# A change to a kernel

A Trainium2 kernel in Tile. Each change is traced through the code before it is run; then its result is given, and at the end why.

## The inputs

From the reference program:

~~~python
D_MODEL = 1024
BATCH = 1
SEQ = 512
DEPTH = 1
DEC_BATCH = 1
DEC_SEQ = 2048
PAST_LEN = 128
N_HEADS = 8
QK_NOPE = 64
QK_ROPE = 32
V_DIM = 64
Q_RANK = 256
KV_RANK = 128
ATTN_W = N_HEADS * V_DIM
Q_BLOCK = 128
ROPE_THETA = 10000.0
SSM_W = D_MODEL // 2
SSM_GROUP = 16
SSM_GROUPS = SSM_W // SSM_GROUP
SSM_STATE = 64
N_DIR = 2
DT_MIN = 1e-3
DT_MAX = 1e-1
IN_W = Q_RANK + KV_RANK + QK_ROPE + SSM_W
MIX_W = ATTN_W + SSM_W
D_FF = 4 * D_MODEL
EPS = 1e-6
kernel_name = "hymba_s5_mla_encoder"
_first_inputs = setup_inputs
_narrow_inputs = setup_inputs
~~~

The reference program's inputs, by name, type and shape:

~~~text
x_prompt: float32 [1, 512, 1024]
x_sample: float32 [1, 2048, 1024]
norm1_g: float32 [1, 1024]
w_in: float32 [1, 1024, 928]
q_norm_g: float32 [1, 256]
w_uq: float32 [1, 256, 768]
kv_norm_g: float32 [1, 128]
w_ukv: float32 [1, 128, 1024]
lam_re: float32 [1, 2, 32, 64]
lam_im: float32 [1, 2, 32, 64]
log_dt: float32 [1, 2, 32]
b_re: float32 [1, 2, 32, 64, 16]
b_im: float32 [1, 2, 32, 64, 16]
c_re: float32 [1, 2, 32, 16, 64]
c_im: float32 [1, 2, 32, 16, 64]
d_skip: float32 [1, 512]
w_glu: float32 [1, 512, 512]
b_glu: float32 [1, 512]
attn_out_g: float32 [1, 512]
ssm_out_g: float32 [1, 512]
w_out: float32 [1, 1024, 1024]
norm2_g: float32 [1, 1024]
w_mlp1: float32 [1, 1024, 4096]
w_mlp2: float32 [1, 4096, 1024]
final_g: float32 [1024]
~~~

## The kernel

This version passes the check below. Parts that the changes do not touch are left out, as marked.

~~~python
from contextlib import ExitStack
import numpy as np
import concourse.bass as bass
import concourse.tile as tile
from concourse import mybir
F32 = mybir.dt.float32
F32R = mybir.dt.float32r
AF = mybir.ActivationFunctionType
ALU = mybir.AluOpType
AX = mybir.AxisListType
PSUM = bass.MemoryType.PSUM
D = 1024
TP, TS = 512, 2048
T = TP + TS
NB = T // 512
H = 8
G = 32
EPS = 1e-6
SCALE = 1.0 / float(np.sqrt(96.0))
NJ = 322
FF = 4096
NG = 2
ENG = mybir.EngineType
ATT_COST = 1.2
PRE_COST = 1.28
WAIT = 7
DVE_SUM = (2, 4)
POOL_X = ()
GLU_AT = 20
GLU_LAG = 0.0
QB = 1
SPARE = True
PT = 2
MX = 3
HB = 10
SSM_COST = 6.5
V_AT = 6
UR = 3
QR = 2
E_STT = False
N2, N3 = 10, 6
K_AT = 2
S0, S1 = 5, 30
PREP_AT = 11.0
GLU_COST = 2.6
R_COST = 5.2
Q_COST = 1.0
FX, FU, FM = True, True, True
X_POOL = False
QK_COST = 0.87
ES = 16
EW = [w for w in (8, 16, 32, 64, 128, 256) if w >= ES]
SLOT = 0.5
SSM_P = 9.8
QKV = [("k", 0), ("q", 4), ("v", 0), ("q", 5), ("k", 1), ("v", 1), ("q", 0), ("k", 2), ("v", 2), ("q", 1),
       ("k", 3), ("v", 3), ("q", 2), ("q", 3)]
UH = 10
QO = 2
QP = 3
CX = 4
CB = 1
A1_COST = 5.2
DEC_SB = True
SPY = 1
MANUAL = (ENG.PE, ENG.Activation, ENG.DVE, ENG.Pool, ENG.SP)
def order(n):
    return np.arange(n).reshape(n // 8, 8).T.reshape(-1)
def result(gen):
    while True:
        try:
            next(gen)
        except StopIteration as e:
            return e.value
def paced(state):
    while state:
        s = min(state, key=lambda s: s[:2])
        try:
            r = next(s[2])
        except StopIteration:
            state.remove(s)
            continue
        s[0] += r
        yield r
class Later:
    def __init__(self):
        self.due = []
    def __bool__(self):
        return bool(self.due)
    def add(self, n, f):
        while len(self.due) < n:
            self.due.append([])
        self.due[n - 1].append(f)
    def step(self):
        for f in self.due.pop(0) if self.due else ():
            f()
class Weights:
    DMA, HI, LO = 6, 4, 3
    def __init__(self, build, pool, raw_pool, srcs):
        self.build, self.pool, self.raw_pool, self.srcs = build, pool, raw_pool, srcs
        self.raw, self.tiles = {}, {}
        self.n = [0, 0, 0]
        self.clock = self.used = 0
    def load(self, upto):
        while self.n[0] < min(upto, len(self.srcs)):
            raw = self.raw_pool.tile([128, 4, 128], F32, tag="wr", name="wr")
            self.build.dma(raw, self.srcs[self.n[0]][0])
            self.raw[self.n[0]] = raw
            self.n[0] += 1
    def cast(self, upto):
        while self.n[1] < min(upto, len(self.srcs)):
            i = self.n[1]
            self.load(i + 1)
            wh = self.pool.tile([128, 4, 128], F32R, tag="wh", name="wh")
            wl = self.pool.tile([128, 4, 128], F32R, tag="wl", name="wl")
            self.build.hi(wh, self.raw[i])
            self.tiles[i] = (wh, wl)
            self.n[1] += 1
    def rest(self, upto):
        while self.n[2] < min(upto, len(self.srcs)):
            i = self.n[2]
            self.cast(i + 1)
            wh, wl = self.tiles[i]
            self.build.lo(wl, self.raw.pop(i), wh, self.srcs[i][1])
            self.n[2] += 1
    def tick(self):
        c = self.clock
        if c % 1 == 0:
            self.rest(int(c) + self.LO)
        else:
            self.cast(int(c) + self.HI)
            self.load(int(c) + self.DMA)
        self.clock += 0.5
    def take(self):
        self.rest(self.used + 1)
        self.used += 1
        return self.tiles.pop(self.used - 1)
class Build:
    def __init__(self, tc, ins, outs):
        self.tc, self.nc, self.i, self.o = tc, tc.nc, ins, outs
        self.spare = None
    def dma(self, out, in_):
        self.nc.sync.dma_start(out=out, in_=in_)
    def hi(self, out, in_, **kw):
        self.nc.scalar.activation(out, in_, AF.Copy, **kw)
    def lo(self, out, in_, hi, eng=None):
        (eng or self.nc.vector).tensor_tensor(out, in_, hi.bitcast(F32), ALU.subtract)
    def mm3(self, ps, wh, wl, xh, xl, start=True, stop=True):
        mm = self.nc.tensor.matmul
        mm(ps, wh, xh, start=start, stop=False)
        mm(ps, wh, xl, start=False, stop=False)
        mm(ps, wl, xh, start=False, stop=stop)
    def pool(self, es, side, name, bufs, psum=False):
        kw = {"space": PSUM} if psum else {}
        return es.enter_context(self.tc.tile_pool(name=name, bufs=bufs, side=side, **kw))
    def constants(self, pool):
        nc = self.nc
        self.ones = pool.tile([128, 128], F32, name="ones")
        nc.vector.memset(self.ones, 1.0)
        self.ident = pool.tile([128, 128], F32, name="ident")
        self.dma(self.ident, self.i["ident"])
        self.mhalf = pool.tile([128, 1], F32, name="mhalf")
        nc.vector.memset(self.mhalf, -0.5)
        self.gains = pool.tile([128, 36], F32, name="gains")
# ... lines 164 to 168 left out
    def rstd(self, sq, dim, ps_pool, sp, ptag, keep=None, by=None):
        nc = self.nc
        n = sq.shape[-1] // 128
        st = ps_pool.tile([128, n], F32, tag=ptag, name="stat")
        for j in range(n):
            nc.tensor.matmul(st[:, j:j + 1], sq[:, 128 * j:128 * j + 128], self.ones[:, 0:1], start=True, stop=True)
        c = sp.tile([128, n], F32, tag="stcol", name="stcol") if keep is None else keep
# ... lines 176 to 187 left out
        r = ps_pool.tile([128, 128 * n], F32, tag=ptag, name="rstd")
# ... lines 189 to 192 left out
    def load_w(self, pool, raw_pool, name, nk, cols, step, gains=None, between=None):
        wh = pool.tile([128, nk, cols], F32R, name=name + "h")
        wl = pool.tile([128, nk, cols], F32R, name=name + "l")
        for k in range(0, nk, step):
            raw = raw_pool.tile([128, step, cols], F32, tag="wraw", name="wraw")
# ... lines 198 to 210 left out
    def ssum(self, x, n, sp, tag):
        nc = self.nc
        w = x.shape[-1]
        sq = sp.tile([128, n, w], F32, tag=tag, name=tag)
        for k in range(n):
            nc.scalar.activation(sq[:, k], x[:, k], AF.Square)
        m = n
        while m > 1:
            m //= 2
            nc.gpsimd.tensor_tensor(sq[:, 0:m], sq[:, 0:m], sq[:, m:2 * m], ALU.add)
        return sq[:, 0]
    def project_u(self, es):
        nc = self.nc
        S = "right"
        wp = self.pool(es, S, "uw", 1)
# ... lines 226 to 233 left out
        def split_x(k):
            h_ = xp.tile([128, 512], F32R, tag="xh", name="xh")
            l_ = xp.tile([128, 512], F32R, tag="xl", name="xl")
            self.hi(h_, x[:, k])
            self.lo(l_, x[:, k], h_)
            xh.append(h_)
            xl.append(l_)
        def first_x(k):
            self.dma(x[:, k], self.i["xT"][:, k, 0:512])
            split_x(k)
        x = xr.tile([128, 8, 512], F32, tag="x", name="x")
        wh, wl = self.load_w(wp, rp, "w_u", 8, 512, 1, self.g1, first_x)
        yield 0.0
        for b in range(NB):
            if b:
                x = xr.tile([128, 8, 512], F32, tag="x", name="x")
# ... lines 250 to 254 left out
            acc = sp.tile([128, 512], F32, tag="acc", name="acc", bufs=2)
            add = nc.vector if b in DVE_SUM else nc.gpsimd
            for k in range(8):
                sq = acc if k == 0 else sp.tile([128, 512], F32, tag="sq", name="sq", bufs=4)
# ... lines 259 to 262 left out
            rs = sp.tile([128, 512], F32, tag="rs", name="rs", bufs=2)
            nc.scalar.activation(rs, r, AF.Copy)
            self.dma(self.rs1[b:b + 1], rs[0:1])
            for ms in ((0, 1), (2, 3)):
                todo = [(m, pm.tile([128, 512], F32, tag="mm", name="mm")) for m in ms]
# ... lines 268 to 271 left out
                for m, ps in todo:
                    o = op.tile([128, 512], F32, tag="o", name="o")
# ... lines 274 to 276 left out
    def store_u(self, m, t0, o):
        n = o.shape[1]
        if t0 < TP:
            d, j = self.uT[m][:, t0 // 64:(t0 + n) // 64, 0:64], 64
        else:
            d, j = self.uT[m][:, (t0 - TP) // 256:(t0 - TP + n) // 256, 64:320], 256
        self.dma(d, o.rearrange("p (t j) -> p t j", j=j))
    def project_qkv(self, es):
        nc = self.nc
        S = "right"
        wp = self.pool(es, S, "qw", 1)
# ... lines 288 to 291 left out
        with ExitStack() as es_c:
# ... lines 293 to 299 left out
            def load_x(n):
                if n < 2 * NB:
                    xs[n] = []
                    for k in range(0, 8, 2):
                        x = xr.tile([128, 2, 256], F32, tag="x", name="x")
                        self.dma(x, self.i["xT"][:, k:k + 2, 256 * n:256 * n + 256])
                        xs[n] += [x[:, 0], x[:, 1]]
            def latents(b):
                later = Later()
                rs = cp.tile([128, 512], F32, tag="rs", name="rs")
                self.dma(rs, self.rs1[b:b + 1].to_broadcast([128, 512]))
                for n in (2 * b, 2 * b + 1):
                    t0 = 256 * (n % 2)
                    x, xh, xl = xs.pop(n), [], []
                    for k in range(8):
                        h_ = xp.tile([128, 256], F32R, tag="xh", name="xh")
                        l_ = xp.tile([128, 256], F32R, tag="xl", name="xl")
# ... lines 317 to 324 left out
                    for m in (2, 0, 1, 3):
                        mm = 64 if m == 3 else 128
                        ps = pm.tile([128, 512], F32, tag="mm", name="mm")[0:mm, 0:256]
# ... lines 328 to 333 left out
                        if n == 2 * b:
# ... lines 335 to 338 left out
                            c[b][m] = sp.tile([128, 512], F32, tag=f"c{m}", name=f"c{m}", bufs=2 if m == 3 else 1)
                        def out(m=m, mm=mm, ps=ps, t0=t0):
                            d = c[b][m][0:mm, t0:t0 + 256]
                            if m < 3:
                                self.hi(d, ps)
                            else:
                                nc.vector.tensor_tensor(d, ps, rs[0:mm, t0:t0 + 256], ALU.mult)
                        later.add(1, out)
                while later:
                    later.step()
                    yield 0.4
            load_x(0)
# ... lines 351 to 356 left out
    def qkv(self, b, c, normed, sp, op, pm, weights):
        nc = self.nc
        V, S, GP = nc.vector, nc.scalar, nc.gpsimd
        kvh, kvl, uqh, uql = weights
        cols = lambda m: slice(m * 128, (m + 1) * 128)
        later = Later()
        c = c.pop(b)
        def step(cost):
            later.step()
            return cost
        tok = slice(b * 512, (b + 1) * 512)
        cq_t = sp.tile([128, 512], F32, tag="cos", name="cos")
        sn_t = sp.tile([128, 512], F32, tag="sin", name="sin")
        sk_t = sp.tile([64, 512], F32, tag="sik", name="sik")
# ... lines 371 to 373 left out
        tmp = lambda n: sp.tile([128, 512], F32, tag=f"r{n}", name=f"r{n}")
# ... lines 375 to 380 left out
        for n, (ks, gains, dim) in enumerate((((2,), self.gkv, 128), ((0, 1), self.gq, 256))):
# ... lines 382 to 389 left out
            for j, k in enumerate(ks):
                ch = sp.tile([128, 512], F32R, tag=f"ch{k}", name=f"ch{k}")
                cl = sp.tile([128, 512], F32R, tag=f"cl{k}", name=f"cl{k}")
                V.scalar_tensor_tensor(c[k], c[k], gains[:, j:j + 1], r, ALU.mult, ALU.mult)
                split[k] = ch, cl
                later.add(1, lambda ch=ch, k=k: self.hi(ch, c[k]))
                later.add(2, lambda cl=cl, ch=ch, k=k: self.lo(cl, c[k], ch))
                yield step(0.8)
        for _ in range(3):
            yield step(0.6)
        normed[0] = b
        (ckh, ckl), cq = split[2], [split[0], split[1]]
        turn = [0]
        def put(ps, tile_, h_, l_, view, store):
            turn[0] += 1
            if turn[0] % PT:
                later.add(1, lambda: self.hi(h_, view(ps)))
                later.add(2, lambda: self.lo(l_, view(ps), h_))
            else:
                o = op.tile([128, 512], F32, tag="ev", name="ev")
                later.add(1, lambda: S.activation(o, ps, AF.Copy))
                later.add(1, lambda: self.hi(h_, view(o)))
                later.add(2, lambda: self.lo(l_, view(o), h_, GP))
            later.add(4, lambda: store(tile_.bitcast(F32)))
        def put_rows(ps, store, n=128):
            o = op.tile([n, 2, 512], F32R, tag="qk", name="qk")
            put(ps, o, o[:, 0], o[:, 1], lambda x: x, store)
        kr = c[3]
        t1, t2 = tmp(0)[0:32], tmp(1)[0:32]
        ko = op.tile([32, 2, 512], F32R, tag="ro", name="kro", bufs=1)
        V.tensor_tensor(t1, kr[0:32], cq_t[0:32], ALU.mult)
        V.tensor_tensor(t2, kr[32:64], sk_t[32:64], ALU.mult)
        V.tensor_tensor(t1, t1, t2, ALU.add)
        later.add(1, lambda: self.hi(ko[:, 0], t1))
        later.add(2, lambda: self.lo(ko[:, 1], t1, ko[:, 0]))
        later.add(4, lambda: self.dma(self.Kr[b], ko.bitcast(F32)))
        yield step(1.2)
        rp_ = []
        for kind, m in QKV:
            ps = pm.tile([128, 512], F32, tag="mm", name="mm")
            if kind == "k":
                self.mm3(ps, kvh[:, 0, cols(m)], kvl[:, 0, cols(m)], ckh, ckl)
                put_rows(ps, lambda o, m=m: self.dma(self.Ks[b][2 * m:2 * m + 2], o))
            elif kind == "v":
                tt = slice(m * 128, (m + 1) * 128)
                self.mm3(ps, ckh[:, tt], ckl[:, tt], kvh[:, 0, 512:], kvl[:, 0, 512:])
                vo = op.tile([128, 4, 4, 64], F32R, tag="qk", name="vo")
                put(ps, vo, vo[:, :, 1:3], vo[:, :, 0:4:3],
                    lambda x: x.rearrange("p (a e d) -> p a e d", a=4, e=2),
                    lambda o, m=m: self.dma(self.Vs[b][m], o.rearrange("p a (e s) d -> p (a e) (s d)", e=2)))
            else:
                for k in range(2):
                    self.mm3(ps, uqh[:, k, cols(m)], uql[:, k, cols(m)], *cq[k], k == 0, k == 1)
                if m < 4:
                    put_rows(ps, lambda o, m=m: self.dma(self.Qs[b][2 * m:2 * m + 2, 0:64], o))
                else:
                    c_, s_ = tmp(2 * m - 8), tmp(2 * m - 7)
                    later.add(1, lambda c_=c_, ps=ps: V.tensor_tensor(c_, ps, cq_t, ALU.mult))
                    later.add(1, lambda s_=s_, ps=ps: V.tensor_tensor(s_, ps, sn_t, ALU.mult))
                    rp_.append((c_, s_))
                    if m == 5:
                        (c1, s1), (c2, s2) = rp_
                        later.add(2, lambda: GP.tensor_tensor(c1, c1, s2, ALU.subtract))
                        later.add(2, lambda: GP.tensor_tensor(c2, c2, s1, ALU.add))
                        def rope(r_, x):
                            o = op.tile([128, 2, 512], F32R, tag="ro", name="qr", bufs=1)
                            self.hi(o[:, 0], x)
                            later.add(1, lambda: self.lo(o[:, 1], x, o[:, 0], GP))
                            later.add(3, lambda: self.dma(self.Qs[b][:, 64 + 16 * r_:80 + 16 * r_], o.bitcast(F32)))
                        later.add(4, lambda: rope(0, c1))
                        later.add(8, lambda: rope(1, c2))
            yield step(1.1)
            yield step(1.1)
        while later:
            yield step(0.8)
    def cmul(self, outr, outi, ar, ai, br, bi, t, engs, conj=False):
        e1, e2 = engs
        t1, t2 = t
        e1.tensor_tensor(t1, ar, br, ALU.mult)
        e2.tensor_tensor(t2, ai, bi, ALU.mult)
        e1.tensor_tensor(outr, t1, t2, ALU.add if conj else ALU.subtract)
        e2.tensor_tensor(t1, ai, br, ALU.mult)
        e1.tensor_tensor(t2, ar, bi, ALU.mult)
        e2.tensor_tensor(outi, t1, t2, ALU.subtract if conj else ALU.add)
    def ssm_prep(self, kp, tp):
        nc = self.nc
        V, S = nc.vector, nc.scalar
        def t32(name, pool=tp, n=32):
            return pool.tile([128, n], F32, name=name)
        par = tp.tile([128, 3, 32], F32, name="par")
# ... lines 480 to 491 left out
        c1 = 6.28125
        c2 = float(np.float32(np.round((2 * np.pi - c1) * 2 ** 21) / 2 ** 21))
# ... lines 494 to 500 left out
        S.activation(cs, r, AF.Sin, scale=0.5)
        V.tensor_tensor(cs, cs, cs, ALU.mult)
        V.tensor_scalar(cs, cs, -2.0, 1.0, ALU.mult, ALU.add)
        P = tp.tile([128, 2, 32, 9], F32, name="P")
        tm = tp.tile([128, 2, 32, 16], F32, name="tm")
# ... lines 506 to 517 left out
        e8 = tp.tile([128, 2, 32], F32, name="e8")
# ... lines 519 to 527 left out
        self.r8 = kp.tile([128, 32], F32, name="r8")
# ... lines 529 to 531 left out
        self.pin = kp.tile([128, 2, 32, 8], F32, name="pin")
        pw = tp.tile([128, 2, 32, 8], F32, name="pw")
# ... lines 534 to 537 left out
        self.pout = kp.tile([128, 2, 32, 8], F32, name="pout")
# ... lines 539 to 548 left out
        bf = tp.tile([128, 2, 32], F32, name="bf")
# ... lines 550 to 552 left out
        B = tp.tile([128, 2, 32, 16], F32, name="B")
        self.dma(B, self.i["Bm"])
        self.bb = kp.tile([128, 2, 32, 16], F32, name="bb")
# ... lines 556 to 558 left out
        C = tp.tile([128, 2, 32, 16], F32, name="C")
        self.dma(C, self.i["Cm"])
        self.Cz = kp.tile([128, 2, 32, 2, 16], F32, name="Cz")
# ... lines 562 to 566 left out
        self.Dc = kp.tile([128, 32], F32, name="Dc")
        self.dma(self.Dc, self.i["Dm"])
        self.mask = kp.tile([128, NJ], F32, name="mask")
        self.dma(self.mask, self.i["mask"])
        self.Es = kp.tile([128, 2, 32, ES], F32, name="Es")
        self.Ek = kp.tile([128, len(EW), 3, 32], F32, name="Ek")
        E, te = self.Es, tp.tile([128, 2, 32, 16], F32, name="te")
        st_ = tp.tile([128, 2, 32], F32, name="step")
# ... lines 575 to 579 left out
        while w < 512:
# ... lines 581 to 588 left out
            t1, nx = t32("sqe"), tp.tile([128, 2, 32], F32, tag="nx", name="nx")
# ... lines 590 to 596 left out
    def ssm(self, es):
        tc, nc = self.tc, self.nc
        V, S, GP, PE = nc.vector, nc.scalar, nc.gpsimd, nc.tensor
        L = "left"
        bp = self.pool(es, L, "sb", 1)
        wp = self.pool(es, L, "sw", 2)
        gp = self.pool(es, L, "sg", 2)
        ps_y = self.pool(es, L, "spy", 1, True)
        Ub = [bp.tile([128, NJ], F32, name=f"U{n}") for n in range(2)]
        for u in Ub:
            V.memset(u[:, 64:65], 0.0)
            V.memset(u[:, 321:322], 0.0)
        def prep(gb):
            gs = slice(NG * gb, NG * gb + NG)
            shp = [128, NG, 8, 16]
            bh = lambda x: x.unsqueeze(3).to_broadcast(shp)
            bt = lambda x: x.unsqueeze(2).to_broadcast(shp)
            flat = lambda x: x.rearrange("p c g t h -> p c g (t h)")
            t = {}
            def products(key, pool, tab, mat, sub, add):
                ar, ai = bh(tab[:, 0, gs]), bh(tab[:, 1, gs])
                br, bi = bt(mat[0]), bt(mat[1])
                def first():
                    t[key] = pool.tile([128, 2, NG, 8, 16], F32, tag=key, name=key)
                    t["tm"] = bp.tile([128, 2, NG, 8, 16], F32, tag="tm", name="tm")
                    GP.tensor_tensor(t["tm"][:, 0], ar, br, ALU.mult)
                return [first,
                        lambda: GP.tensor_tensor(t["tm"][:, 1], ai, bi, ALU.mult),
                        lambda: GP.tensor_tensor(t[key][:, 0], t["tm"][:, 0], t["tm"][:, 1], sub),
                        lambda: GP.tensor_tensor(t["tm"][:, 0], ai, br, ALU.mult),
                        lambda: GP.tensor_tensor(t["tm"][:, 1], ar, bi, ALU.mult),
                        lambda: GP.tensor_tensor(t[key][:, 1], t["tm"][:, 0], t["tm"][:, 1], add)]
            def skip():
                t["dd"] = bp.tile([128, NG, 16], F32, tag="dd", name="dd")
                V.tensor_tensor(t["dd"], self.ident[:, 0:16].unsqueeze(1).to_broadcast([128, NG, 16]),
                                self.Dc[:, gs].unsqueeze(2).to_broadcast([128, NG, 16]), ALU.mult)
                C = t["C"]
                GP.tensor_tensor(C, self.Cz[:, :, gs, 0], self.Cz[:, :, gs, 1], ALU.add)
            def kernel_rows():
                Mf = flat(t["M"])
                t["kw"] = kw = ps_y.tile([128, NG, 2, 16], F32, tag="y", name="kw")
                for g in range(NG):
                    gg = NG * gb + g
                    z = kw[0:16, g, 1]
                    PE.matmul(kw[:, g], Mf[:, 0, g], self.Cz[:, 0, gg], start=True, stop=False)
                    for c in range(2):
                        PE.matmul(z, Mf[:, c, g, 112:128], self.Cz[:, c, gg, 0], start=False, stop=False)
                    PE.matmul(z, self.ident[:, 0:16], t["dd"][:, g], start=False, stop=False)
                    PE.matmul(kw[:, g], Mf[:, 1, g], self.Cz[:, 1, gg], start=False, stop=True)
            def rows_out():
                t["ws"] = bp.tile([128, NG, 2, 16], F32, tag="ws", name="ws")
                V.tensor_copy(t["ws"], t["kw"])
            W = self.Wd[gb]
            def store():
                for g in range(NG):
                    st0 = W[g].rearrange("k r h -> r k h")
                    self.dma(st0[7:15], t["ws"][:, g, 1])
                    self.dma(st0[0:7], t["ws"][0:112, g, 0])
            def spread():
                t["T"] = wp.tile([128, NG, 128], F32, tag="T", name="T")
                for g in range(NG):
                    src = bass.AP(tensor=W.tensor, offset=W.offset + g * 3840, ap=[[16, 8], [240, 16], [1, 128]])
                    self.dma(t["T"][:, g], src)
            def turn():
                t["tr"] = ps_y.tile([128, 2, NG, 128], F32, tag="y", name="tr")
                for c in range(2):
                    for g in range(NG):
                        PE.transpose(t["tr"][:, c, g], flat(t["M"])[:, c, g], self.ident)
            def turned():
                t["Mt"] = wp.tile([128, 2, NG, 128], F32, tag="Mt", name="Mt")
                self.hi(t["Mt"], t["tr"])
            t["C"] = C = bp.tile([128, 2, NG, 16], F32, tag=f"C{gb % 2}", name="C")
            m = products("M", bp, self.pin, (self.bb[:, 0, gs], self.bb[:, 1, gs]), ALU.subtract, ALU.add)
            o = products("O", wp, self.pout, (C[:, 0], C[:, 1]), ALU.subtract, ALU.add)
            stages = [(-5 + n, f) for n, f in enumerate(m)] + [(1.5, skip)]
            stages += [(4, kernel_rows), (6, rows_out), (8, store), (12, spread), (14, turn), (16, turned)]
            stages += [(2.5 + 1.2 * n, f) for n, f in enumerate(o)]
            return t, sorted(stages, key=lambda s: s[0])
        def group(gg, t):
            g = gg % NG
            m_, g8 = gg // 8, gg % 8
            U = Ub[gg % 2]
            s = {}
            def load():
                src = self.uT[m_][16 * g8:16 * g8 + 16].rearrange("h t j -> t h j")
                self.dma(U[:, 0:64], src[:, :, 0:64])
                self.dma(U[:, 65:321], src[:, :, 64:320])
            def start():
                s["E"] = gp.tile([128, 3, NJ], F32, tag="E", name="E")
                S.activation(s["E"][:, 0:2, 0:ES], self.Es[:, :, gg], AF.Copy)
            def scaled(n):
                w = EW[n]
                k = min(w, NJ - w)
                E = s["E"]
                er, ei, en = (self.Ek[:, n, c, gg:gg + 1] for c in range(3))
                s["te"] = te = bp.tile([128, 2, 2, 128], F32, tag="te", name="te")
                S.activation(te[:, 1, 0, 0:k], E[:, 1, 0:k], AF.Copy, scale=en)
                S.activation(te[:, 1, 1, 0:k], E[:, 0, 0:k], AF.Copy, scale=ei)
                S.activation(te[:, 0, :, 0:k], E[:, 0:2, 0:k], AF.Copy, scale=er)
            def doubled(n):
                w = EW[n]
                k = min(w, NJ - w)
                GP.tensor_tensor(s["E"][:, 0:2, w:w + k], s["te"][:, 0, :, 0:k], s["te"][:, 1, :, 0:k], ALU.add)
            def rest():
                S.activation(s["E"][:, 2], s["E"][:, 1], AF.Copy, scale=-1.0)
            def decay():
                s["dec"] = gp.tile([128, NJ], F32, tag="dec", name="dec")
                S.activation(s["dec"], self.mask, AF.Copy, scale=self.r8[:, gg:gg + 1])
            def inner():
                s["S"] = ps_s.tile([128, 2, 512], F32, tag="S", name="S")
                for c in range(2):
                    PE.matmul(s["S"][:, c, 0:NJ], t["Mt"][:, c, g], U, start=True, stop=True)
            def rotate():
                s["r1"] = r1 = gp.tile([128, 2, NJ], F32, tag="r1", name="r1")
                Sv, E = s["S"][:, :, 0:NJ], s["E"]
                V.tensor_tensor(r1, Sv, E[:, 0:1].to_broadcast([128, 2, NJ]), ALU.mult)
                V.tensor_tensor(Sv, Sv, E[:, 2:0:-1], ALU.mult)
                V.tensor_tensor(r1, Sv[:, ::-1], r1, ALU.add)
            def scan(back):
                dec = s["dec"]
                rf, Yf = s["r1"].rearrange("p c j -> p (c j)"), s["S"].rearrange("p c j -> p (c j)")
                if not back:
                    V.memset(Yf[:, 1:2 * NJ + 1:2 * NJ - 1], 0.0)
                for c in (1, 0) if back else (0, 1):
                    f_, e_ = slice(c * NJ, c * NJ + NJ), c * NJ + NJ
                    if back:
                        b_ = slice(e_ - 1, c * NJ - 1 if c else None, -1)
                        V.tensor_tensor_scan(Yf[64:128, b_], dec[64:128, ::-1], rf[64:128, b_], 0.0, ALU.mult, ALU.add)
                    else:
                        V.tensor_tensor_scan(Yf[0:64, 2 + c * NJ:2 + e_], dec[0:64], rf[0:64, f_], 0.0,
                                             ALU.mult, ALU.add)
            def unrotate():
                Yv = s["S"].rearrange("p c j -> p (c j)")[:, 1:2 * NJ + 1].rearrange("p (c j) -> p c j", c=2)
                E, x = s["E"], s["r1"]
                V.tensor_tensor(x, Yv, E[:, 0:1].to_broadcast([128, 2, NJ]), ALU.mult)
                V.tensor_tensor(Yv, Yv, E[:, 1:3], ALU.mult)
                V.tensor_tensor(x[:, ::-1], Yv, x[:, ::-1], ALU.add)
            def outer():
                O, x = flat(t["O"]), s["r1"]
                s["y"] = yp = ps_y.tile([128, NJ], F32, tag="y", name="yp")
                PE.matmul(yp, t["T"][:, g], U, start=True, stop=False)
                for c in range(2):
                    PE.matmul(yp, O[:, 1 - c, g], x[:, 1 - c], start=False, stop=c == 1)
            def gelu():
                s["ge"] = gp.tile([128, NJ], F32, tag="ge", name="ge")
                S.activation(s["ge"], s["y"], AF.Gelu_apprx_tanh)
            def store():
                self.dma(self.gT[m_][16 * g8:16 * g8 + 16].rearrange("h t j -> t h j"), s["ge"])
            flat = lambda x: x.rearrange("p c g t h -> p c g (t h)")
            stages = [(-8, load), (-10, start)]
            step = 9.0 / len(EW)
            for n in range(len(EW)):
                stages += [(-9.5 + step * n, lambda n=n: scaled(n)), (-9.5 + step * (n + 0.6), lambda n=n: doubled(n))]
            stages += [(-0.4, rest), (-3.2, decay), (0, inner), (2, rotate), (4.5, lambda: scan(False)),
                       (5.5, lambda: scan(True)), (6.5, unrotate), (9, outer), (11, gelu), (13, store)]
            return stages
        mats = {}
        mats[0], first = prep(0)
        for _, f in first:
            f()
        yield "manual"
        ps_s = self.pool(es, L, "sps", 2, True)
        events = []
        for gb in range(1, G // NG):
            mats[gb], stages = prep(gb)
            events += [(20 * gb - 10 + s, 1, gb, f) for s, f in stages]
        for gg in range(G):
# ... lines 764 to 770 left out
    def load_glu(self, k):
        self.dma(self.w_raw, self.i["w_glu"][:, k])
        self.hi(self.w_glu[0][:, k], self.w_raw)
        self.lo(self.w_glu[1][:, k], self.w_raw, self.w_glu[0][:, k])
    def glu(self, es, wp):
        nc = self.nc
        L = "left"
# ... lines 778 to 781 left out
        bg = wp.tile([128, 4], F32, name="bg")
        self.dma(bg, self.i["b_glu"])
        nc.vector.tensor_scalar(bg, bg, 0.5, None, ALU.mult)
        later = Later()
        g, gh, gl = {}, {}, {}
        def load(b):
            g[b] = gp.tile([128, 4, 512], F32, tag="g", name="g", bufs=3)
            gv = g[b].rearrange("p m (t j) -> p m t j", j=(64 if b == 0 else 256))
            for m in range(4):
                if b == 0:
                    self.dma(gv[:, m], self.gT[m, :, ::-1, 0:64])
                else:
                    self.dma(gv[:, m], self.gT[m, :, 9 - 2 * b:7 - 2 * b if b < 4 else None:-1, 65:321])
        def split(b, k):
            if k == 0:
                gh[b] = gp.tile([128, 4, 512], F32R, tag="gh", name="gh")
                gl[b] = gp.tile([128, 4, 512], F32R, tag="gl", name="gl")
            self.hi(gh[b][:, k], g[b][:, k])
            later.add(1, lambda: self.lo(gl[b][:, k], g[b][:, k], gh[b][:, k]))
# ... lines 801 to 810 left out
        for b in range(NB):
            for m in range(4):
                c = slice(128 * m, 128 * m + 128)
                ps = pm.tile([128, 512], F32, tag="mm", name="mm")
# ... lines 815 to 819 left out
                th = op.tile([128, 512], F32, tag="th", name="th")
                so = op.tile([128, 512], F32, tag="so", name="so")
                def gate(m=m, th=th, so=so, b=b):
                    nc.vector.scalar_tensor_tensor(so, th, 1.0, g[b][:, m], ALU.add, ALU.mult)
# ... lines 824 to 834 left out
    def attention(self, es):
        tc, nc = self.tc, self.nc
        V, S, GP, PE = nc.vector, nc.scalar, nc.gpsimd, nc.tensor
        R = "right"
# ... lines 839 to 845 left out
        Vt = [cp.tile([128, 16, 3, 64], F32R, name=f"V{n}") for n in range(2)]
        Kt = [cp.tile([97, 4, 2, 512], F32R, name=f"K{n}") for n in range(2)]
        onesel = cp.tile([128, 2, 128], F32, name="onesel")
# ... lines 849 to 855 left out
        def load_q(job, pool=qp):
            q = pool.tile([97, 2, 2, 512], F32R, tag="q", name="q")
            (h, b, _, n), (h2, b2, _, _) = job
            src = self.Qs[b:b2 + 1, h] if n > 1 else self.Qs[b, h:h2 + 1:2]
            self.dma(q[0:96].bitcast(F32), src.rearrange("b p c j -> p b c j"))
            return q
        def load_k(e, k, r):
            self.dma(Kt[e][0:64].bitcast(F32), k.rearrange("b p c j -> p b c j"))
            self.dma(Kt[e][64:96].bitcast(F32), r.rearrange("b p c j -> p b c j"))
        def load_v(e, v):
            self.dma(Vt[e][:, :, e:e + 2].bitcast(F32), v.rearrange("b t p d -> p (b t) d"))
        def load(job):
            h = job[0][0]
            load_k(h % 2, self.Ks[1:5, h], self.Kr[1:5])
            return load_q(job)
        def load_vs(job):
            h = job[0][0]
            load_v(h % 2, self.Vs[1:5, :, :, h])
        def maxpass(job, q):
            mx = ep.tile([128, 8, 4], F32, tag="mx", name="mx", bufs=2)
            nc_ = job[0][3]
            for i in range(8):
                h, _, c0, _ = job[i // 4]
                for c in range(nc_):
                    if self.spare is not None and (4 * i + c) % 2:
                        ps = self.spare.tile([128, 512], F32, tag="p", name="m")
                    elif st["alone"] and (i + c) % MX:
                        ps = ps_s.tile([128, 512], F32, tag="s", name="m")
                    else:
                        ps = ps_m.tile([128, 512], F32, tag="m", name="m")
# ... lines 886 to 889 left out
            if nc_ > 1:
                m1 = ep.tile([128, 8], F32, tag="m1", name="m1", bufs=2)
# ... lines 892 to 895 left out
            ps = ps_m.tile([128, 512], F32, tag="m", name="mt")
            PE.transpose(ps[0:8, 0:128], m1, self.ident)
            nm = ep.tile([8, 128], F32R, tag="nm", name="nm", bufs=2)
# ... lines 899 to 903 left out
            def __init__(self, key, q, i):
                self.h, self.b, self.c0, slots = key
                self.e, self.q, self.n = self.h % 2, q[:, i], 4 * slots
                self.prev = self.acc = self.A = None
        late, ready = [], []
        st = {"n": 0, "open": None, "fin": None, "free": -1, "done": 0, "alone": False, "v": None}
        def tick(a=None, i=0):
            st["n"] += 1
            n = st["n"]
            if a is not None:
                k, q = Kt[a.e], a.q
                b, ks = a.c0 + i // 4, slice(i % 4 * 128, i % 4 * 128 + 128)
                ps = ps_s.tile([128, 512], F32, tag="s", name="s")
# ... lines 917 to 919 left out
                ph = pp.tile([128, 512], F32R, tag="ph", name="ph")
                pl = pp.tile([128, 512], F32R, tag="pl", name="pl")
# ... lines 922 to 927 left out
            for _ in range(2):
# ... lines 929 to 931 left out
                if st["open"] is not o:
# ... lines 933 to 935 left out
                    o.A = ps_a.tile([128, 512], F32, tag="A", name="A")
                    o.B = ps_a.tile([128, 512], F32, tag="B", name="B")
# ... lines 938 to 946 left out
            while late:
# ... lines 948 to 951 left out
                elif j == 1:
                    o.acc = ep.tile([128, 512], F32, tag="acc", name="acc", bufs=2)
# ... lines 954 to 959 left out
        def finish(a):
# ... lines 961 to 964 left out
            al = ep.tile([128, 512], F32, tag="al", name="al")
            bt = ep.tile([128, 512], F32, tag="bt", name="bt")
# ... lines 967 to 975 left out
        def flush():
            while late or ready or st["fin"] is not None:
                result(tick())
                yield 0.6
# ... lines 980 to 1008 left out
        first = None
# ... lines 1010 to 1030 left out
                    def soon(j=j):
                        qs[j + 1] = load(jobs[j + 1])
                        return maxpass(jobs[j + 1], qs[j + 1]), 34, S0, S1
# ... lines 1034 to 1037 left out
    def split(self, dst_h, dst_l, src, eng=None):
        self.hi(dst_h, src)
        self.lo(dst_l, src, dst_h, eng)
    def norm(self, xs, dim, pp, scale=1.0):
        acc = self.mt.tile([128, 512], F32, tag="acc", name="acc", bufs=1)
        for k, x in enumerate(xs):
            self.add_square(acc, x, k, scale)
            yield
        yield
        return (yield from self.rstd(acc, dim, pp, self.mt, "p"))
    def add_square(self, acc, x, k, scale=1.0):
        if k == 0:
            self.nc.scalar.activation(acc, x, AF.Square, scale=scale)
            return
        t = self.mt.tile([128, 512], F32, tag="sq", name="sq", bufs=2)
        self.nc.scalar.activation(t, x, AF.Square, scale=scale)
        self.nc.gpsimd.tensor_tensor(acc, acc, t, ALU.add)
    def mlp_pre(self, b, hx, pp, wo):
        self.spare = pp if b < 2 and SPARE else None
        nc = self.nc
        V, S, GP = nc.vector, nc.scalar, nc.gpsimd
        tok = slice(b * 512, (b + 1) * 512)
        x = hx.tile([128, 8, 512], F32, tag="xa", name="xa")
        h = hx.tile([128, 8, 512], F32R, tag="h", name="h")
        l = hx.tile([128, 8, 512], F32R, tag="l", name="l")
        cs = self.mt.tile([128, 8, 4], F32, tag="cs", name="cs", bufs=1)
# ... lines 1064 to 1073 left out
        def scale(ks, r):
            prev = None
            for k in ks:
                V.scalar_tensor_tensor(x[:, k], x[:, k], self.gm[:, k:k + 1], r, ALU.mult, ALU.mult)
                self.hi(h[:, k], x[:, k])
                if prev is not None:
                    self.lo(l[:, prev], x[:, prev], h[:, prev])
                prev = k
                yield
            self.lo(l[:, prev], x[:, prev], h[:, prev])
        def rows():
            for k in range(4):
                rr = self.mt.tile([128, 512], F32, tag="rr", name="rr", bufs=2)
                for e in range(2):
                    self.dma(rr[64 * e:64 * e + 64], dr[2 * k + e:2 * k + e + 1].to_broadcast([64, 512]))
                yield rr
        rs = rows()
# ... lines 1091 to 1103 left out
        acc = self.mt.tile([128, 512], F32, tag="acc", name="acc", bufs=1)
        self.spare = None
        for m in range(8):
            ps = pp.tile([128, 512], F32, tag="p", name="ps")
# ... lines 1108 to 1122 left out
        h = hx.tile([128, 8, 512], F32R, tag="h", name="h")
        l = hx.tile([128, 8, 512], F32R, tag="l", name="l")
        prev = None
        for k in range(8):
            t = self.mt.tile([128, 512], F32, tag="sq", name="t", bufs=2)
# ... lines 1128 to 1133 left out
    def mlp(self, b, side):
        nc = self.nc
        V, S, GP = nc.vector, nc.scalar, nc.gpsimd
        hs, ls, xa = self.streams[b]
        later = []
        todo = None
        def step():
            nonlocal todo
            for f in later.pop(0) if later else ():
                f()
            self.ws.tick()
            if todo is None:
                todo = side()
            if todo is not None:
                next(todo, None)
        def hidden():
            ps = self.mp.tile([128, 512], F32, tag="p", name="ps")
# ... lines 1151 to 1158 left out
            t = self.mt.tile([128, 512], F32, tag="t", name="t", bufs=2)
            zh = self.mz.tile([128, 512], F32R, tag="zh", name="zh")
            zl = self.mz.tile([128, 512], F32R, tag="zl", name="zl")
# ... lines 1162 to 1165 left out
        def project(zs, final):
            for m0 in (0, 4):
                ws = [self.ws.take() for _ in range(2)]
                for m in range(4):
                    step()
                    ps = self.mp.tile([128, 512], F32, tag="p", name="ps")
                    for j, ((wh, wl), (zh, zl)) in enumerate(zip(ws, zs)):
                        self.mm3(ps, wh[:, m], wl[:, m], zh, zl, j == 0, j == 1)
                        yield 0.64
                    V.tensor_tensor(xa[:, m0 + m], ps, xa[:, m0 + m], ALU.add)
                    if final is not None:
                        self.add_square(final, xa[:, m0 + m], m0 + m)
# ... lines 1178 to 1186 left out
        acc = self.mt.tile([128, 512], F32, tag="acc", name="acc", bufs=1)
# ... lines 1188 to 1192 left out
    def mlp_tail(self, b, pp):
        xa = self.streams[b][2]
        yield
        r = yield from self.rstd(self.sq, D, pp, self.mt, "p")
        yield
        for k in range(8):
            self.nc.vector.scalar_tensor_tensor(xa[:, k], xa[:, k], self.gf[:, k:k + 1], r, ALU.mult, ALU.mult)
            if k % 2:
                self.dma(self.o["yT"][:, k - 1:k + 1, b * 512:(b + 1) * 512], xa[:, k - 1:k + 1])
            yield
    def w_list(self, kind):
        P, V = self.nc.gpsimd, self.nc.vector
        if kind == "out":
            return [(self.i["w_out"][m][:, k:k + 4], V) for m in range(8) for k in (4, 0)]
        out = []
        nf = FF // 128
        for f in range(nf):
            out += [(self.i["w1"][f][:, k:k + 4], V if f == 0 else P) for k in (0, 4)]
            if f % 2 == 0 and f or f == nf - 1:
                f0 = f - 1 if f == nf - 1 else f - 2
                out += [(self.i["w2"][f0 + j][:, k:k + 4], V) for k in (0, 4) for j in range(2)]
        return out
    def mlps(self):
        self.streams = {}
        with ExitStack() as es, ExitStack() as es_r:
            L = "left"
# ... lines 1219 to 1228 left out
            def costed(gen):
                for c in gen:
                    yield c or PRE_COST
# ... lines 1232 to 1241 left out
                def gen():
                    if b > 1:
                        yield from self.mlp_tail(b - 1, mp)
                        yield from (None for _ in range(40))
                    if b + 1 < NB:
                        yield from self.mlp_pre(b + 1, hr if b % 2 else hl, mp, wo)
# ... lines 1248 to 1264 left out
        self.Qs = d([NB, H, 96, 2, 512], F32, name="Qs")
# ... lines 1266 to 1272 left out
    def left(self, upto):
        yield PREP_AT
        with ExitStack() as gl:
# ... lines 1276 to 1283 left out
            self.w_glu = [wp.tile([128, 4, 512], F32R, name="w_glu" + c) for c in "hl"]
            self.w_raw = wp.tile([128, 512], F32, name="w_raw")
# ... lines 1286 to 1289 left out
    def right(self, upto):
        self.rsc = self.rsc_pool.tile([128, NB, 4], F32, name="rsc")
# ... lines 1292 to 1303 left out
    def run(self, upto=99):
        self.scratch()
        self.flags = set()
        with ExitStack() as root:
            self.rsc_pool = self.pool(root, "left", "const", 1)
            self.constants(self.rsc_pool)
            threads = [self.left(upto), self.right(upto)]
            state = drive([[0.0, i, g, None] for i, g in enumerate(threads)], self.flags)
            if state:
                self.flags.add("manual")
                with self.tc.manual_schedule(engines=set(MANUAL)):
                    drive(state, self.flags)
# ... lines 1316 to 1335 left out
def layouts(inputs):
    f = {k: np.asarray(v) for k, v in inputs.items()}
    A = np.ascontiguousarray
# ... lines 1339 to 1359 left out
    d["cosT"] = A(np.tile(cos, (8, 1)))
    d["sinT"] = A(np.tile(sin, (8, 1)))
# ... lines 1362 to 1382 left out
def finish(yT):
    y = np.asarray(yT).transpose(1, 0, 2).reshape(D, T).T
    outs = []
    for y_, n in ((y[:TP], TP), (y[TP:], TS)):
        o = np.empty((1, n, D), np.float32)
        o[0, order(n)] = y_
        outs.append(o)
    return tuple(outs)
def kernel(**inputs):
    import concourse.bacc as bacc
    from concourse.bass_utils import run_bass_kernel_spmd
    nc = bacc.Bacc("TRN2", target_bir_lowering=False, num_devices=1)
    arrays = layouts(inputs)
    ins = {k: nc.dram_tensor(k, v.shape, mybir.dt.from_np(v.dtype), kind="ExternalInput").ap()
           for k, v in arrays.items()}
    outs = {"yT": nc.dram_tensor("yT", (128, 8, T), F32, kind="ExternalOutput").ap()}
    with tile.TileContext(nc, schedule_with_timeline_sim=True) as tc:
        Build(tc, ins, outs).run()
    r = run_bass_kernel_spmd(nc, [arrays], core_ids=[0])
    return finish(r.results[0]["yT"])
~~~

## The check

Each version is built for the chip and then run in the instruction-level simulator with its race detector on. The run must end, and the outputs must be finite and agree with the reference within bounds. A version can fail by a data race, a semaphore race, a deadlock, NaN or inf, wrong values, a read of memory that it has not written, or a refusal by the build. The simulator fills memory that was never written with NaN and refuses most reads of bytes that still belong to an earlier tile. Tile gives a tile its slot at its first write; tiles of one tag take their slots in the order in which the code first writes them, while other ready work may be reordered; a deadlock over slots is found when the kernel is built.

## Change 1, to the kernel above

~~~diff
--- before.py
+++ after.py
@@ -51,6 +51,7 @@
 ES = 16
 EW = [w for w in (8, 16, 32, 64, 128, 256) if w >= ES]
 SLOT = 0.5
+EV = 2
 SSM_P = 9.8
 QKV = [("k", 0), ("q", 4), ("v", 0), ("q", 5), ("k", 1), ("v", 1), ("q", 0), ("k", 2), ("v", 2), ("q", 1),
        ("k", 3), ("v", 3), ("q", 2), ("q", 3)]
@@ -343,7 +344,7 @@
                                 self.hi(d, ps)
                             else:
                                 nc.vector.tensor_tensor(d, ps, rs[0:mm, t0:t0 + 256], ALU.mult)
-                        later.add(1, out)
+                        later.add(2, out)
                 while later:
                     later.step()
                     yield 0.4
@@ -400,20 +401,25 @@
         normed[0] = b
         (ckh, ckl), cq = split[2], [split[0], split[1]]
         turn = [0]
-        def put(ps, tile_, h_, l_, view, store):
+        def put(ps, shape, parts, view, store):
             turn[0] += 1
-            if turn[0] % PT:
-                later.add(1, lambda: self.hi(h_, view(ps)))
-                later.add(2, lambda: self.lo(l_, view(ps), h_))
-            else:
-                o = op.tile([128, 512], F32, tag="ev", name="ev")
-                later.add(1, lambda: S.activation(o, ps, AF.Copy))
-                later.add(1, lambda: self.hi(h_, view(o)))
-                later.add(2, lambda: self.lo(l_, view(o), h_, GP))
-            later.add(4, lambda: store(tile_.bitcast(F32)))
-        def put_rows(ps, store, n=128):
-            o = op.tile([n, 2, 512], F32R, tag="qk", name="qk")
-            put(ps, o, o[:, 0], o[:, 1], lambda x: x, store)
+            via = turn[0] % PT == 0
+            t = {}
+            def first():
+                t["o"] = o = op.tile(shape, F32R, tag="qk", name="qk")
+                t["hl"] = h_, l_ = parts(o)
+                t["x"] = ps
+                if via:
+                    t["x"] = op.tile([128, 512], F32, tag="ev", name="ev")
+                    S.activation(t["x"], ps, AF.Copy)
+                self.hi(h_, view(t["x"]))
+            def second():
+                self.lo(t["hl"][1], view(t["x"]), t["hl"][0], GP if via else V)
+            later.add(EV, first)
+            later.add(EV + 1, second)
+            later.add(EV + 3, lambda: store(t["o"].bitcast(F32)))
+        def put_rows(ps, store):
+            put(ps, [128, 2, 512], lambda o: (o[:, 0], o[:, 1]), lambda x: x, store)
         kr = c[3]
         t1, t2 = tmp(0)[0:32], tmp(1)[0:32]
         ko = op.tile([32, 2, 512], F32R, tag="ro", name="kro", bufs=1)
@@ -433,8 +439,7 @@
             elif kind == "v":
                 tt = slice(m * 128, (m + 1) * 128)
                 self.mm3(ps, ckh[:, tt], ckl[:, tt], kvh[:, 0, 512:], kvl[:, 0, 512:])
-                vo = op.tile([128, 4, 4, 64], F32R, tag="qk", name="vo")
-                put(ps, vo, vo[:, :, 1:3], vo[:, :, 0:4:3],
+                put(ps, [128, 4, 4, 64], lambda o: (o[:, :, 1:3], o[:, :, 0:4:3]),
                     lambda x: x.rearrange("p (a e d) -> p a e d", a=4, e=2),
                     lambda o, m=m: self.dma(self.Vs[b][m], o.rearrange("p a (e s) d -> p (a e) (s d)", e=2)))
             else:
@@ -444,20 +449,20 @@
                     put_rows(ps, lambda o, m=m: self.dma(self.Qs[b][2 * m:2 * m + 2, 0:64], o))
                 else:
                     c_, s_ = tmp(2 * m - 8), tmp(2 * m - 7)
-                    later.add(1, lambda c_=c_, ps=ps: V.tensor_tensor(c_, ps, cq_t, ALU.mult))
-                    later.add(1, lambda s_=s_, ps=ps: V.tensor_tensor(s_, ps, sn_t, ALU.mult))
+                    later.add(EV, lambda c_=c_, ps=ps: V.tensor_tensor(c_, ps, cq_t, ALU.mult))
+                    later.add(EV, lambda s_=s_, ps=ps: V.tensor_tensor(s_, ps, sn_t, ALU.mult))
                     rp_.append((c_, s_))
                     if m == 5:
                         (c1, s1), (c2, s2) = rp_
-                        later.add(2, lambda: GP.tensor_tensor(c1, c1, s2, ALU.subtract))
-                        later.add(2, lambda: GP.tensor_tensor(c2, c2, s1, ALU.add))
+                        later.add(EV + 1, lambda: GP.tensor_tensor(c1, c1, s2, ALU.subtract))
+                        later.add(EV + 1, lambda: GP.tensor_tensor(c2, c2, s1, ALU.add))
                         def rope(r_, x):
                             o = op.tile([128, 2, 512], F32R, tag="ro", name="qr", bufs=1)
                             self.hi(o[:, 0], x)
-                            later.add(1, lambda: self.lo(o[:, 1], x, o[:, 0], GP))
-                            later.add(3, lambda: self.dma(self.Qs[b][:, 64 + 16 * r_:80 + 16 * r_], o.bitcast(F32)))
-                        later.add(4, lambda: rope(0, c1))
-                        later.add(8, lambda: rope(1, c2))
+                            later.add(2, lambda: self.lo(o[:, 1], x, o[:, 0], GP))
+                            later.add(4, lambda: self.dma(self.Qs[b][:, 64 + 16 * r_:80 + 16 * r_], o.bitcast(F32)))
+                        later.add(EV + 3, lambda: rope(0, c1))
+                        later.add(EV + 8, lambda: rope(1, c2))
             yield step(1.1)
             yield step(1.1)
         while later:
@@ -602,7 +607,7 @@
         wp = self.pool(es, L, "sw", 2)
         gp = self.pool(es, L, "sg", 2)
         ps_y = self.pool(es, L, "spy", 1, True)
-        Ub = [bp.tile([128, NJ], F32, name=f"U{n}") for n in range(2)]
+        Ub = [bp.tile([128, NJ], F32, name=f"U{n}") for n in range(3)]
         for u in Ub:
             V.memset(u[:, 64:65], 0.0)
             V.memset(u[:, 321:322], 0.0)
@@ -666,16 +671,16 @@
                 t["Mt"] = wp.tile([128, 2, NG, 128], F32, tag="Mt", name="Mt")
                 self.hi(t["Mt"], t["tr"])
             t["C"] = C = bp.tile([128, 2, NG, 16], F32, tag=f"C{gb % 2}", name="C")
-            m = products("M", bp, self.pin, (self.bb[:, 0, gs], self.bb[:, 1, gs]), ALU.subtract, ALU.add)
+            m = products("M", wp, self.pin, (self.bb[:, 0, gs], self.bb[:, 1, gs]), ALU.subtract, ALU.add)
             o = products("O", wp, self.pout, (C[:, 0], C[:, 1]), ALU.subtract, ALU.add)
-            stages = [(-5 + n, f) for n, f in enumerate(m)] + [(1.5, skip)]
-            stages += [(4, kernel_rows), (6, rows_out), (8, store), (12, spread), (14, turn), (16, turned)]
-            stages += [(2.5 + 1.2 * n, f) for n, f in enumerate(o)]
+            stages = [(-12 + n, f) for n, f in enumerate(m)] + [(-4, skip)]
+            stages += [(-1, kernel_rows), (1.5, rows_out), (4, store), (9, spread), (9, turn), (12, turned)]
+            stages += [(6 + 1.2 * n, f) for n, f in enumerate(o)]
             return t, sorted(stages, key=lambda s: s[0])
         def group(gg, t):
             g = gg % NG
             m_, g8 = gg // 8, gg % 8
-            U = Ub[gg % 2]
+            U = Ub[gg % 3]
             s = {}
             def load():
                 src = self.uT[m_][16 * g8:16 * g8 + 16].rearrange("h t j -> t h j")
@@ -743,12 +748,12 @@
             def store():
                 self.dma(self.gT[m_][16 * g8:16 * g8 + 16].rearrange("h t j -> t h j"), s["ge"])
             flat = lambda x: x.rearrange("p c g t h -> p c g (t h)")
-            stages = [(-8, load), (-10, start)]
-            step = 9.0 / len(EW)
+            stages = [(-9, load), (-10, start)]
+            step = 10.0 / len(EW)
             for n in range(len(EW)):
-                stages += [(-9.5 + step * n, lambda n=n: scaled(n)), (-9.5 + step * (n + 0.6), lambda n=n: doubled(n))]
-            stages += [(-0.4, rest), (-3.2, decay), (0, inner), (2, rotate), (4.5, lambda: scan(False)),
-                       (5.5, lambda: scan(True)), (6.5, unrotate), (9, outer), (11, gelu), (13, store)]
+                stages += [(-10 + step * n, lambda n=n: scaled(n)), (-10 + step * (n + 0.5), lambda n=n: doubled(n))]
+            stages += [(0, rest), (-3.2, decay), (0, inner), (3, rotate), (4.5, lambda: scan(False)),
+                       (5.5, lambda: scan(True)), (6.5, unrotate), (14, outer), (18, gelu), (21, store)]
             return stages
         mats = {}
         mats[0], first = prep(0)
~~~

### Trace

1. The diff in order.
- Constants: `EV = 2` is added.
- `latents`: `later.add(1, out)` becomes `later.add(2, out)`. It touches the PSUM tag `mm`, `rs` and `c[b][m]`.
- `put`/`put_rows`: the `qk` tile (4 KiB per partition) and the `ev` tile are now created inside `first`. The delays become EV, EV+1 and EV+3.
- The "v" branch passes a shape and a `parts` function in place of `vo`.
- Rope: the delays become EV, EV+1, EV+3 and EV+8, and inside `rope` 2 and 4. It touches `r0..r3` and the tag `ro` (bufs=1).
- `Ub`: three `U` tiles, indexed `gg % 3`.
- `prep`: `M` moves from `bp` (1 buffer) to `wp` (2 buffers), and every stage time moves. It touches the tags `M`, `O`, `tm`, `dd`, `ws`, `T`, `Mt`, `C0`/`C1`, and `y` in PSUM.
- `group`: load, scaled, doubled, rest, rotate, outer, gelu and store move. It touches `E`, `te`, `r1`, `S`, `y`, `ge`.

2. `latents`. `out` binds `m, mm, ps, t0` as defaults, and `rs` stays the tile of this call. `while later: later.step()` stands after both halves, so every `out` still runs. Each `mm` tile lives one step longer; the buffer count of that pool is left out. All four of `c[b]` are written before `qkv` pops them, because of that flush.

3. `put`. Is each name written before it is read? `first` sets `t["o"]`, `t["hl"]` and `t["x"]`; `second` runs one step later, and the store two steps after that. `t` is local to each `put` call, and `ps` is a parameter, so nothing is bound late. `t["hl"] = h_, l_ = parts(o)` assigns the same pair to both targets. For "v", `o[:, :, 1:3]` and `o[:, :, 0:4:3]` are the views that were passed before. `second` picks `GP if via else V`; on the GP path the source is the SBUF `ev` copy, so GpSimd never receives a PSUM operand. The final `while later` flushes the stores.

4. Rope. `r0..r3` are multiplied at +2; the combines follow the m == 5 multiplies at +3. `rope(0)` is at +5, its low part at +7 and its DMA at +9. `rope(1)` is at +10, so the next `ro` tile is first written after the earlier one's last access was issued. The single `ro` slot is free of a cycle by that order.

5. `U`. Group times rest on lines left out (764 to 770), so call the base of group gg X + 10gg, as the 20 per pair implies. Load is at -9, the last read (`outer`) at +14, and the next load of the same buffer at +21. Column 64 and column 321 of `U2` come from the same `for u in Ub` memsets. With three buffers no load precedes the last read in program order.

6. Group ties. `start` and `scaled(0)` are both at -10, and `rest` and `inner` both at 0. The sort of `events` is left out; under a stable sort, `stages` lists `start` before `scaled(0)`, and `rest`/`inner` touch different tiles. `te` has one buffer: scaled is at -10, -8, -6, -4, -2 and doubled at -9, -7, -5, -3, -1. The next group's first scaled is at 0, after the last doubled at -1, so `te` tiles never overlap. `E[:, 2]` is written at 0 and read from +3. `r1` now lives from +3 to +14; with two buffers its slot is wanted again at +23.

7. `y`, one slot. Pair stages are at 20gb - 10 + s: `kw` from 20gb - 11 to 20gb - 8.5, and `tr` from 20gb - 1 to 20gb + 2. `yp` covers +14 to +18 of its group. Modulo 10 the first two occupy 9 to 2, and with a base that is a multiple of 10 `yp` occupies 4 to 8. These are disjoint under that base, which itself is not printed.

8. `M` and `O` in `wp`, two buffers. `M(gb)` is first written at 20gb - 20 and last read by `turn` at 20gb - 1. `M(gb+1)` starts at 20gb - 2, but its tile is first written at 20gb, after that read; `M(gb+2)` starts at 20gb + 18, after the last read. `O(gb)` starts at 20gb - 4, and `O(gb+2)` at 20gb + 36. With a base 10 after the pair's start, the last `outer` of gb is at 20gb + 34, so two buffers do.

9. `tm`. Both products use `t["tm"] = bp.tile([128, 2, NG, 8, 16], F32, tag="tm", name="tm")`, and `bp` has one buffer. Do the lifetimes still separate? In the old version, O of gb ran at 20gb - 7.5 to 20gb - 1.5, and M of gb+1 at 20gb + 5 to 20gb + 10: disjoint.
In the new version, `(6 + 1.2 * n, f)` gives O(gb) at 20gb + (-4, -2.8, -1.6, -0.4, 0.8, 2). `(-12 + n, f)` gives M(gb+1) at 20gb + (-2, -1, 0, 1, 2, 3). For gb = 1: O(1) at 16, 17.2, 18.4, 19.6, 20.8, 22; M(2) at 18, 19, 20, 21, 22, 23. They interleave. The unseen group base plays no part, since both are pair events from the printed `events +=` line.

10. Follow the Pool order for gb = 1.
- 16: O(1) `first` writes `tm_a[:,0]`.
- 17.2: writes `tm_a[:,1]`.
- 18: M(2) `first` makes `tm_b` and writes `tm_b[:,0]`.
- 18.4: O(1) reads both halves of `tm_a`.
- 19.6, 20.8, 22: O(1) rewrites and reads `tm_a`.

`tm_b` needs the only `tm` slot at its first write. `tm_a` gives that slot up only after its last accessor, the add at 22. Both are `GP.tensor_tensor`, so both sit on Pool.

11. Could the scheduler move the O instructions ahead of the M(2) write? `ssm` yields `"manual"` before these events, and `run` then drives the rest within `manual_schedule(engines=set(MANUAL))`, with `ENG.Pool` in `MANUAL`. Pool keeps the written order. `drive` is left out, but the flag is set right before that drive. The Trainium skill's architecture page gives each engine its own instruction stream, and its PSUM page calls the GpSimd queue strict FIFO, so nothing behind the stuck write can pass it. The write at 18 waits for the access at 22, which stands behind it on the same queue: a cycle.

12. Remaining places. `skip` is now at -4 and writes `C` after `Cz` exists; O reads it from +6. `dd` and `ws` (one buffer each) are written and consumed within one pair period: `dd` from -4 to -1, `ws` from 1.5 to 4. `T` is spread at +9, after the row store at +4. Space grows by a 2048 B tile for `M` and, before padding, a 1288 B tile for `U2`; the total cannot be formed from the printed lines.

13. Weighing. The `tm` cycle is met for gb = 1 and each later pair but the last, and is certain as long as Pool follows the written order. The `y` slot and the tie order rest on unseen lines and show no fault. Space is the only earlier refusal possible, with no evidence for it. The forecast is a slot deadlock over `tm`, found when the kernel is built.

Verdict before the run: it deadlocks (chance of passing: 4 in 100).

### Result

The version deadlocked.

~~~text
DeadlockException: Deadlock detected!
Tile tm_1829 (needed by I-1830, InstTensorTensor from kernel.py::627) is waiting for a slot of tag 'tm' (without tag= or offset=, a tile's tag is its name) of pool 'sb' (bufs=1); all of that tag's slots are held by tm_1788.
Tile rs_1998 (needed by I-1999, InstDMACopy from kernel.py::143) is waiting for a slot of tag 'rs' (without tag= or offset=, a tile's tag is its name) of pool 'cw' (bufs=1); all of that tag's slots are held by rs_1529.
Tile yp_1949 (needed by I-1950, InstMatmult from kernel.py::742) is waiting for a slot of tag 'y' of pool 'spy' (bufs=1); all of that tag's slots are held by tr_1852.
If the tiles on a line above must be live at the same time, raise bufs= for their tag or give some of them another tag.
  line 1404, in kernel: with tile.TileContext(nc, schedule_with_timeline_sim=True) as tc:
~~~

## Trying a fix

Steps 9 to 11 found it: `tm_1829` is likely M(2)'s `tm_b` and holder `tm_1788` O(1)'s `tm_a`; the `rs_1998` and `yp_1949` lines likely follow from the stuck Pool queue. Moving O past M(gb+1) separates both uses of `tm` without another buffer.

~~~diff
--- before.py
+++ after.py
@@ -676,5 +676,5 @@
             stages = [(-12 + n, f) for n, f in enumerate(m)] + [(-4, skip)]
             stages += [(-1, kernel_rows), (1.5, rows_out), (4, store), (9, spread), (9, turn), (12, turned)]
-            stages += [(6 + 1.2 * n, f) for n, f in enumerate(o)]
+            stages += [(14 + 1.2 * n, f) for n, f in enumerate(o)]
             return t, sorted(stages, key=lambda s: s[0])
         def group(gg, t):
~~~

O(gb) now runs from 20gb+4 to 20gb+10, after M(gb+1) ends at 20gb+3 and before M(gb+2) starts at 20gb+18, so `tm` never overlaps. With the likely group base 20gb+10, `outer` reads O at 20gb+24 and 20gb+34; O(gb+2) starts at 20gb+44, and `C` is rewritten at 20gb+26. No space is added. What remains is a hidden fault in unseen lines, such as the `mm` buffers in `latents`, or the SBUF total. Chance of passing: 84 in 100.

The patched version passed the check.

The pass confirms that with O at `14 + 1.2 * n` one `tm` slot serves both products; the patched version was not run on a chip. The patch cures the fault, since O no longer uses `tm` while M(gb+1) does. It keeps the direction in which the change moved O: O(gb) started at 20gb - 7.5 before the change and at 20gb - 4 with it, and now starts at 20gb + 4. The forecast's group base rests on left-out lines. A separate `tm` tag per product would also part the two tiles, at 2048 B more; that was not run, and the lines that would show whether the space is there are left out.

## Why change 1 failed

The rule that decides the case: a tile's first write waits until the last access to the tile holding its slot, so where both stand on one engine kept in written order, that access has to be written first. It comes from the check's slot rule and `MANUAL`, which contains Pool. Before the change O(1) ran from 12.5 to 18.5 and M(2) from 25 to 30, so the one `tm` slot was free in time.

On a chip. The build stops while the instructions are being ordered, so no program exists and nothing reaches a chip.

The trace in hindsight. Steps 9 to 11 decided it, and they hold: the two products interleave on the single `tm` slot, and the fixed Pool order closes the cycle. Recounting the `te`, `U`, `r1`, `M` and `O` intervals and the 2048 B and 1288 B tile sizes gives the same values. Step 13 is too strong where it calls space the only earlier refusal possible: step 2 had left the buffer count of the `mm` pool open, and too few buffers there could also have stopped the build. Steps 2, 5 to 10 and 12 leaned on left-out lines (buffer counts, group base, event sort, space total), and step 11 on the unseen `drive`; the message confirms the slot wait there. The failing build gave no verdict on step 7's `y` slot. The patched version keeps the change's other moves, changes only the times of O, and passes, so neither the `y` slot, the `mm` buffers nor the space total hid a second fault.

To carry over. When stage times of a software pipeline are moved, list the first write and last use of each tile of a tag, and count how many of them are live at once. If there are more than its `bufs`, a first write waits on a tile still in use. Where that tile's last access stands behind the write on one engine kept in written order, and no other slot of the tag comes free, the wait never ends. A last access on another engine closes a cycle only if it waits, directly or through other queues, on that write.
